# A change to a kernel

A Trainium2 kernel in raw Bass. Each change is traced through the code before it is run; then its result is given, and at the end why.

## The inputs

From the reference program:

~~~python
D_MODEL = 1024
BATCH = 1
SEQ = 512
DEPTH = 1
HEAD_DIM = 64
SCALE = HEAD_DIM ** -0.5
EPS = 1e-6
NEG = -1e30
DIL_PAIRS = ((128, 1), (512, 4), (2048, 16))
N_DIL_GROUPS = len(DIL_PAIRS)
HEADS_A = 8
WIDTH_A = N_DIL_GROUPS * HEADS_A * HEAD_DIM
OUT_A = HEADS_A * HEAD_DIM
ROT_DIM_A = HEAD_DIM // 4
THETA_PARTIAL = 500000.0
HEADS_B_Q = 8
HEADS_B_KV = 2
WIDTH_B_Q = HEADS_B_Q * HEAD_DIM
WIDTH_B_KV = HEADS_B_KV * HEAD_DIM
OUT_B = WIDTH_B_Q
Q_BLOCK = 128
GRID_W = 64
THETA_AXIAL = 10000.0
N_BRANCHES = 2
IN_COLS = 3 * WIDTH_A + WIDTH_B_Q + 2 * WIDTH_B_KV + N_BRANCHES * D_MODEL
N_EXPERTS = 32
TOP_K = 4
D_FF = 1024
SWIGLU_LIMIT = 7.0
SWIGLU_ALPHA = 1.702
EXPERT_BLOCK = 128
DEPTH_2 = 2
CHUNK = 64
NEG_INF = -1e30
N_BRANCH = 3
BR_WIDTH = 512
SGU_BLOCK = 128
SGU_GROUPS = 8
SGU_GROUP_DIM = BR_WIDTH // SGU_GROUPS
MLA_HEADS = 8
MLA_NOPE = 64
MLA_ROPE = 32
MLA_V = 64
MLA_QK = MLA_NOPE + MLA_ROPE
MLA_Q_RANK = 256
MLA_KV_RANK = 128
ROPE_BASE = 10000.0
def setup_inputs(seed=0):
    out = dict(first_inputs(seed))
    for name, value in second_inputs(seed + 1).items():
        if name != "x":
            out[name + "_2"] = value
    return out
def setup_inputs(seed=0):
    import zlib
    import numpy as np
    out = dict(_drawn_inputs(seed))
    spreads = {}
    factors = {'b_gate': 6.055,
     'kn_a': 4.745,
     'qn_b': 3.036,
     'b_gate_up': 3.193,
     'b_down': 3.562,
     'sgu_ln_b_2': 5.314,
     'mla_q_norm_g_2': 5.081,
     'mla_kv_norm_g_2': 3.425}
    for name, (base, spread) in spreads.items():
        noise = np.random.default_rng([zlib.crc32(name.encode()), seed]).standard_normal(out[name].shape)
        drawn = base * np.exp(spread * noise) if base else spread * noise
        out[name] = __import__('jax').numpy.asarray(drawn.astype(out[name].dtype))
    for name, factor in factors.items():
        out[name] = (out[name] * factor).astype(out[name].dtype)
    return out
~~~

## The kernel

This version passes the check below. Parts that the changes do not touch are left out, as marked.

~~~python
from contextlib import ExitStack
import numpy as np
import concourse.bass as bass
from concourse import mybir
P = 128
S = 512
TT = S // P
D = 1024
E = 64
EPS = 1e-6
NEG = -1e30
ATT_SCALE = E ** -0.5
DILATIONS = ((128, 1), (512, 4), (2048, 16))
GRID_W = 64
NE, TOPK = 32, 4
LIMIT, ALPHA = 7.0, 1.702
BS = 96
LPE = -(-S // BS)
WAYS = 1 << 14
PART = -(-WAYS // BS)
MAXBLK = S * TOPK // BS + NE
# ... lines 22 to 24 left out
I32 = mybir.dt.int32
U32 = mybir.dt.uint32
# ... lines 27 to 58 left out
        ("ident", np.eye(P)), ("ropeA_c", tiled(ca)), ("ropeA_s", tiled(sa)),
# ... lines 60 to 64 left out
        ("iota_p", np.tile(np.arange(P) * PART, (P, 1))), ("slot1", tiled(np.arange(S * TOPK)) + 1),
# ... lines 66 to 80 left out
def build(nc, A, out):
    ctx = ExitStack()
    with ctx:
        consts = constant_parts()
# ... lines 85 to 91 stand in the diff
        for n, a in consts:
            CO[n] = off
            off += a.shape[1]
# ... lines 95 to 97 left out
        MASKA = off
        MW = TT * WIDE
        off += MW // 2
        SC = off
        PTS = SC + 3072
        QST = PTS + 1536
        SM = QST + 1536
        GROW = SM + 1024
        BIG = GROW + 1536
        LB = BIG + 6144
        POST = MASKA
        def v(o, n, p=P, p0=0):
            return AR[p0:p0 + p, o:o + n]
        def v2(o, a, b, p=P, p0=0):
            return AR[p0:p0 + p, o:o + a * b].rearrange("p (a b) -> p a b", a=a)
# ... lines 113 to 116 left out
        ident = v(CO["ident"], P)
        x3 = v2(X, TT, D)
        hT = v2(HT, 8, S)
        Wh = [v2(W, 4, 512), v2(W + 2048, 4, 512)]
        names = ("ident_in x0_in x1_in x2_in x3_in x_nat x_done post_in gains_in const_in mask_in grow_in norm_sq norm_ms norm_sd norm_h tr tr_free "
                 "w0_in w1_in w0_free wb0_in wb1_in mm ev qk_sq qk_ms qk_sd qk_ready "
                 "biased qk sm p_rdy normed pt_rdy pt_free pv o_done "
# ... lines 124 to 138 stand in the diff
            return count + BASE
        def apart(eng, count):
            if not isinstance(count, int):
                eng.sem_inc(SEM["seen"])
        V, AC, G, PE = nc.vector, nc.scalar, nc.gpsimd, nc.tensor
        ENG = {"pe": PE, "act": AC, "dve": V, "pool": G}
        def fence(who, eng, c):
            ENG[who].drain().then_inc(SEM[who + "_done"], 1)
            for other in ("pe", "act", "dve", "pool"):
                if other != who:
                    eng.wait_ge(SEM[other + "_done"], c.of("fence") + 1)
                    apart(eng, c.of("fence") + 1)
            c["fence"] = c.of("fence") + 1
        def sp_after(sp, c):
            for other in ("pe", "act", "dve", "pool"):
                sp.wait_ge(SEM[other + "_done"], c.of("fence"))
                apart(sp, c.of("fence"))
        class Stage:
            def __init__(self, counts, sp=None, pe=None, act=None, dve=None, pool=None, lead=None, fenced=True):
                self.counts = counts
                self.fenced = fenced
                self.lead = lead
                self.of_sp, self.of_pe, self.of_act, self.of_dve, self.of_pool = sp, pe, act, dve, pool
            def done(self, c):
                c.step(self.counts)
            def sp(self, sp, c):
                if self.fenced:
                    c["fence"] = c.of("fence") + 1
                if self.of_sp:
                    self.of_sp(sp, c)
                self.done(c)
            def pe(self, pe, c):
                if self.fenced:
                    fence("pe", pe, c)
                if self.of_pe:
                    self.of_pe(pe, c)
                self.done(c)
            def act(self, act, c):
                if self.fenced:
                    fence("act", act, c)
                if self.of_act:
                    self.of_act(act, c)
                self.done(c)
            def dve(self, dve, c):
                if self.fenced:
                    fence("dve", dve, c)
                if self.of_dve:
                    self.of_dve(dve, c)
                self.done(c)
            def pool(self, pool, c):
                if self.fenced:
                    fence("pool", pool, c)
                if self.of_pool:
                    self.of_pool(pool, c)
                self.done(c)
# ... lines 194 to 203 left out
        def tr_out(eng, who, c, k, dst, cnt, m=P):
            eng.wait_ge(SEM["tr"], up(c.of("tr") + k + 1))
# ... lines 206 to 209 left out
            if who == "act":
                AC.activation(dst, src, ACT.Copy).then_inc(SEM["tr_free"], 1)
            else:
                V.tensor_copy(dst, src).then_inc(SEM["tr_free"], 1)
        def dense_sp(sp, c, k, src, plain=0, quartered=0, done=None):
            D_, F = c.of("D") + plain, c.of("F") + quartered
            M = c.of("M") + (plain if done is None else done)
            for h in range(2):
# ... lines 218 to 226 left out
                sp.dma_start(dst, s_).then_inc(SEM["w0_in" if h == 0 else "w1_in"], 16)
        def dense_pe(pe, c, k, lhsT, kt, ncols, before=None, moving=None, early=None):
            T, L = c.of("T") + k, c.of("L") + k
            for h in range(2):
                pe.wait_ge(SEM["w0_in" if h == 0 else "w1_in"], 16 * L + 16)
# ... lines 232 to 257 left out
        class Quarters:
# ... lines 259 to 277 left out
            def mix(self, dve, c, f, n=512, some=(0, 1, 2, 3)):
                L, F, w = c.of("L") + f, c.of("F") + f, n // 2
                for i in some:
                    name, x, y, last_use = (("T1", "B12", "B11", 3), ("T2", "B22", "T1", 4),
                                            ("T3", "B22", "B12", 6), ("T4", "B21", "T2", 7))[i]
                    dve.wait_ge(SEM["w0_in" if i == 0 else "w1_in"], 16 * L + 16)
# ... lines 284 to 327 left out
            def act(self, act, c, k, f, i, n=512, across=False):
                T, F, w = c.of("T") + k, c.of("F") + f, 256 if across else n // 2
                bank, after, read = ((0, 1, 3), (2, 3, 1), (0, 4, 2), (0, 6, 0))[i]
# ... lines 331 to 333 left out
            def dve(self, dve, c, k, f, i, dst, n=512, across=False):
# ... lines 335 to 341 left out
                bank, after, put = ((1, 2, 1), (2, 5, 3), (None, 6, 4), (3, 7, 4))[i]
# ... lines 343 to 353 left out
        NORM = {"norm_sq": 4, "norm_ms": 4, "norm_sd": 4, "norm_h": 4, "grow": 1, "tr": 8}
        class Norm:
# ... lines 356 to 378 left out
            def scale(self, dve, c, tt):
# ... lines 380 to 397 left out
        def first_norm():
            def act_(act, c):
# ... lines 400 to 406 left out
            def dve_(dve, c):
# ... lines 408 to 417 left out
        def rotate(dst, src, tc, ts, nh, nb, half, paired=False):
# ... lines 419 to 436 left out
        def qk_tile(k, cfg, prev, next_n=512):
# ... lines 438 to 456 left out
            def act_(act, c):
# ... lines 458 to 494 left out
            def dve_(dve, c):
                for tt in range(TT):
# ... lines 497 to 516 left out
                    nb, half, tc, ts = cfg["rope"]
# ... lines 518 to 548 left out
        def constants():
            def sp_(sp, c):
                for tt in range(TT):
                    sp.dma_start(x3[:, tt], A["x"][0].rearrange("(u r) d -> r u d", r=4)[tt]).then_inc(SEM[f"x{tt}_in"], 16)
                norm_mix.lead(sp, c)
                sp.dma_start(v(CON, P), A["consts"][:, 0:P]).then_inc(SEM["ident_in"], 16)
                heads_1.lead(sp, c)
                sp.dma_start(v(CON + P, NCONST - P), A["consts"][:, P:NCONST]).then_inc(SEM["const_in"], 16)
                sp.dma_start(v(GAINS, 512), A["qk_gains"].partition_broadcast(P)).then_inc(SEM["gains_in"], 16)
                sp.dma_start(v(MASKA, MW // 2).bitcast(BF16), A["masks"]).then_inc(SEM["mask_in"], 16)
            return Stage({}, sp=sp_)
        def project_first():
# ... lines 561 to 601 left out
            def sp_(sp, c):
                sp.wait_ge(SEM["norm_h"], up(4))
                sp.dma_start(x3, A["x"][0].rearrange("(t p) d -> p t d", p=P)).then_inc(SEM["x_nat"], 16)
                for i in range(1, 6):
                    dense_sp(sp, c.inside(i, QKC), 0, lambda h: rows(w_in, 8, h, i * 512, 512))
                dense_sp(sp, c, 6, lambda h: rows(w_in, 8, h, 4608, 512), quartered=6)
                dense_sp(sp, c, 7, lambda h: rows(w_in, 8, h, 5120, 256), quartered=7)
                for i in range(3):
                    dense_sp(sp, c, 8 + i, lambda h: rows(w_in, 8, h, i * 512 + 3072, 512), plain=i, quartered=8)
# ... lines 611 to 614 left out
        def attention(a):
# ... lines 616 to 618 left out
            tiles_of = [a["W"](i) // P for i in range(TT)]
# ... lines 620 to 696 left out
            def act_(act, c):
# ... lines 698 to 718 left out
            def dve_(dve, c):
# ... lines 720 to 732 left out
                    V.tensor_scalar(stat(0, u, 0, 2), stat(2, u, 0, 2), -a["scale"], None, ALU.mult).then_inc(SEM["sm"], 1)
# ... lines 734 to 798 left out
        def transpose_stage(items):
# ... lines 800 to 813 left out
            def dve_(dve, c):
# ... lines 815 to 826 left out
        def merge_stage(base, WB, GS, nbr, yT, w_branch, w_gate, gate_bias, gb_at, Q, early=None):
# ... lines 828 to 844 left out
            def sp_(sp, c0):
                sp_after(sp, c0)
                sp.dma_start(v(gb_at, nbr * D), gate_bias(c0).partition_broadcast(P)).then_inc(SEM["gb_in"], 16)
                for n in range(0, 2):
                    c = c0.inside(n, KC)
                    for b in range(nbr):
                        if n or b > over:
                            dense_sp(sp, c, b, gate_weights(c0, n, b), quartered=of_gates(n, b), done=-n * nbr)
                        if n or b >= over:
                            sp.wait_ge(SEM["mm"], up(4 * (c.of("M") + b)))
                            branch_weights(sp, c0, n, b)
# ... lines 856 to 886 left out
            def act_(act, c0):
                for n in range(0, 2):
                    c = c0.inside(n, KC)
                    for b in range(nbr):
                        def sig(tt):
                            act.wait_ge(SEM["sig_in"], up(c.of("sig") + 4 * b + tt + 1))
                            g = v(gate_at(n, b, tt), 512)
                            AC.activation(g, g, ACT.Sigmoid).then_inc(SEM["sig_out"], 1)
# ... lines 895 to 917 left out
            def dve_(dve, c0):
# ... lines 919 to 924 left out
                dve.wait_ge(SEM["gb_in"], 16 * c0.of("gb") + 16)
                for n in range(0, 2):
                    c = c0.inside(n, KC)
                    for b in range(nbr):
                        def result(i):
                            Q(c).dve(dve, c, b + of_gates(n, b), of_gates(n, b), i, v2(GS, TT, 512))
                        def logits(tt):
                            g = v(GS + 512 * tt, 512)
                            V.tensor_tensor(g, g, v(gb_at + b * D + n * 512, 512), ALU.add).then_inc(SEM["sig_in"], 1)
# ... lines 934 to 962 left out
        def out_products(mT, turn_last, w_out):
            def lead(sp, c0):
                dense_sp(sp, c0, 0, lambda h: rows(w_out(c0), 8, h, 0, 512))
            def sp_(sp, c0):
                dense_sp(sp, c0, 1, lambda h: rows(w_out(c0), 8, h, 512, 512), plain=1)
# ... lines 968 to 976 left out
        def out_stage(mT, turn_last, w_out):
            lead, sp0, pe0 = out_products(mT, turn_last, w_out)
            def sp_(sp, c):
                sp0(sp, c)
# ... lines 981 to 986 stand in the diff
            def dve_(dve, c0):
                dve.wait_ge(SEM["x_nat"], 16)
# ... lines 989 to 996 left out
            def act_(act, c):
# ... lines 998 to 1003 left out
            def pe_(pe, c):
# ... lines 1005 to 1013 left out
                pe.wait_ge(SEM["slot_in"], 48)
# ... lines 1015 to 1018 left out
                norm_ffn.turn(pe, c, 3)
                logits(2)
# ... lines 1021 to 1042 stand in the diff
            G.indirect_dma_start(out=v(XG, D), out_offset=None, in_=H2D,
                                 in_offset=bass.IndirectOffsetOnAxis(ap=v(TOK, 1).bitcast(U32), axis=0),
                                 bounds_check=S - 1, oob_is_err=False).then_inc(SEM["gathered"], 16)
        def router_stage():
# ... lines 1047 to 1053 left out
            Gm = v2(R + 1536, TT, NE)
            addrf = v(R + 1664, 16)
            addr = v(R + 1696, 16).bitcast(I32)
            at_b = v(R + 1776, 16).bitcast(I32)
            row_f, blk_f = v(R + 1808, 16), v(R + 1824, 16)
# ... lines 1059 to 1070 stand in the diff
                PE.matmul(PS[:, 1, 0:128], v(CO["before"], P), v(NOM + NE, 128), start=False, stop=True, skip_group_check=True)
                for q in range(3):
                    last = PE.matmul(PS[:, 1, 64 + NE * q:160], v(CO["ones"], P), v(NOM + NE, 96 - NE * q), start=False, stop=True,
                                     skip_group_check=True)
# ... lines 1075 to 1086 stand in the diff
                    last = PE.matmul(PS[:, 0, 0:LISTS], rows_at[:, a_], slots[:, a_].rearrange("p b e -> p (b e)"),
                                     start=(a_ == 0), stop=(a_ == 15))
                last.then_inc(SEM["listed"], 1)
                pe.wait_ge(SEM["column_rdy"], up(1))
# ... lines 1091 to 1107 stand in the diff
                    V.tensor_tensor(lg[:, tt], PS[:, tt, 0:NE], brow, ALU.add)
                    V.drain()
                    V.max(mx[:, tt], lg[:, tt])
# ... lines 1111 to 1123 left out
                V.tensor_reduce(v(R + 1800, 4), e4, AX.X, ALU.add)
                V.drain()
                V.reciprocal(v(R + 1800, 4), v(R + 1800, 4))
                V.drain()
# ... lines 1128 to 1133 stand in the diff
                dve.wait_ge(SEM["pos_mm"], up(1))
                V.tensor_scalar(posd, PS[:, 1, 0:TT * NE].rearrange("p (t e) -> p t e", t=TT), float(PART), None, ALU.mult)
                V.drain()
# ... lines 1137 to 1150 left out
                    V.scalar_tensor_tensor(v(R + 1856 + 16 * b, 16), blk_f, float(b), v(CO["slot1"], 16), ALU.is_equal, ALU.mult)
# ... lines 1152 to 1154 left out
                for tt in range(TT):
                    V.tensor_tensor(rows_at[:, 4 * tt:4 * tt + 4], v(CO["iota_p"], P).unsqueeze(1).to_broadcast([P, 4, P]),
                                    row_f[:, 4 * tt:4 * tt + 4].unsqueeze(2).to_broadcast([P, 4, P]), ALU.is_equal)
                    V.drain().then_inc(SEM["addr_rdy"], 1)
                cnt, nb, cum = v(TAB, NE), v(TAB + 32, NE), v(TAB + 64, NE)
# ... lines 1160 to 1164 left out
                of, few, row = v(FOUND + 4, 1), v(FOUND + 5, 1), v(FOUND + 6, 1)
                V.tensor_copy(cnt, PS[:, 1, 128:160])
                V.tensor_scalar(row, v(CO["slot1"], 1), -1.0, 0.25, ALU.add, ALU.mult)
# ... lines 1168 to 1201 left out
                V.tensor_copy(v(ALLR, LISTS).bitcast(I32), v(R + 512, LISTS))
                V.drain()
                V.tensor_scalar(v(ALLT, LISTS).bitcast(I32), v(ALLR, LISTS).bitcast(I32), 2, None, ALU.logical_shift_right)
                V.drain()
# ... lines 1206 to 1217 stand in the diff
                G.drain()
                pool.wait_ge(SEM["h2_out"], 16)
                gather(pool, 1)
            return Stage({}, sp=sp_, pe=pe_, act=act_, dve=dve_, pool=pool_, lead=lead, fenced=False)
        GU_, GV_ = HT + 3072, W + 3072
        RSC, BCUR = W + 2561, W + 2564
# ... lines 1224 to 1230 left out
        def expert_stage():
            xg, y = v(XG, D), v(Y_, D)
            xT = v2(XT, 8, P)
            aT = v2(AT_, 8, P)
            rsc, tok = (v(o, 1).bitcast(I32) for o in (RSC, TOK))
            def column(at, col):
# ... lines 1237 to 1251 stand in the diff
                        sp.wait_ge(SEM["ch_free"], up(free))
# ... lines 1253 to 1261 stand in the diff
                    pe.wait_ge(SEM["gathered"], 16 * n)
                    apart(pe, 16 * n)
                    for q in range(8):
                        last = PE.transpose(PS[:, 4 + q // 4, (q % 4) * P:(q % 4 + 1) * P], xg[:, q * P:(q + 1) * P], ident)
# ... lines 1266 to 1278 stand in the diff
                    def products(h, ks):
                        for k in ks:
                            for s in range(2):
                                last = PE.matmul(PS[HB * s:HB * (s + 1), 4 + h], xT[:, k, 0:HB], gate_up(2 * h + s, k),
# ... lines 1283 to 1307 left out
                    def down(more):
                        pe.wait_ge(SEM["y_rdy"], up(j))
                        apart(pe, j)
                        for f in range(8):
                            if f % 2 == 0:
                                arrived(4 + f // 2)
                            if f % 4 == 0:
                                pe.wait_ge(SEM["act_rdy"], up(2 * j + 1 + f // 4))
# ... lines 1316 to 1339 left out
                        gather_T(j + 2)
                        down(more)
                    with pe.If(few > 0):
# ... lines 1343 to 1357 stand in the diff
                        apart(act, 2 * j + h + 1)
                        AC.activation(v(SG_, 512), v(GS_, 512), ACT.Sigmoid, scale=ALPHA).then_inc(SEM["sig_g"], 1)
                    def rows_ready():
                        act.wait_ge(SEM["ch_free"], up(12 * j + 24))
                        apart(act, 12 * j + 24)
                        act.wait_ge(SEM["rows_out"], up(j))
                        apart(act, j)
                    def rows_of_block(more):
# ... lines 1366 to 1377 left out
                        if more:
                            for g in range(4):
                                last = AC.activation(v(Y_ + 256 * g, 256, QB, HB), PS[QB * g:QB * (g + 1), 7 - g // 2, 0:256], ACT.Copy)
                        last.then_inc(SEM["y_rdy"], 1)
                    with act.If(few > 0):
# ... lines 1383 to 1405 stand in the diff
                            return v(BCUR + o + 4 * h, 4).unsqueeze(2).to_broadcast([P, 4, P])
                        dve.wait_ge(SEM["gu_rdy"], up(2 * j + h + 1))
                        apart(dve, 2 * j + h + 1)
# ... lines 1409 to 1415 left out
                        V.scalar_tensor_tensor(v(US_, 512), v(US_, 512), 1.0, v(GS_, 512), ALU.add, ALU.mult)
                        V.drain()
                        dve.wait_ge(SEM["sig_g"], up(2 * j + h + 1))
# ... lines 1419 to 1474 stand in the diff
                        norm_pre.scale(dve, c, tt - 1)
                norm_pre.mean(dve, c, TT - 1)
                norm_pre.scale(dve, c, TT - 1)
            def act_(act, c):
                for tt in range(TT):
                    norm_pre.square(act, c, tt)
                    norm_pre.root(act, c, tt)
# ... lines 1482 to 1488 stand in the diff
                    sp.wait_ge(SEM["x_done"], up(8 + tt + 1))
                    sp.dma_start(out[0, tt * P:(tt + 1) * P], x3[:, tt]).then_inc(SEM["x_out"], 16)
                sp.wait_ge(SEM["x_out"], 64)
# ... lines 1492 to 1498 left out
        def fast_hT(k0, cols, across=(), normed=False):
            def lead(sp, c):
                dense_sp(sp, c, k0, lambda h: rows(w2(c), 8, h, *cols[0]))
            def sp_(sp, c, some=None):
                for k in some or range(1, len(cols)):
                    dense_sp(sp, c, k0 + k, lambda h: rows(w2(c), 8, h, *cols[k]), quartered=k)
# ... lines 1505 to 1507 left out
            def act_(act, c, k, *parts):
                for i in parts:
                    q2(c).act(act, c, k, k, i, cols[k][1], k in across)
            def dve_(dve, c, k, dst, *parts):
# ... lines 1512 to 1516 left out
        def sgu_stage():
# ... lines 1518 to 1520 left out
            def sp_(sp, c):
                sp.wait_ge(SEM["norm_h"], up(c.of("norm_h")))
                l = c.of("layer")
                sp.dma_start(v(POST, D), A["post_g_2"][bass.ds(l, 1)].rearrange("o w -> (o w)").partition_broadcast(P)).then_inc(
                    SEM["post_in"], 16)
                if l == 0:
                    norm_pre.lead(sp, c)
                sp.dma_start(v2(WS, 8, P), A["sgu_w_T"][bass.ds(l, 1)].rearrange("o s g t -> s (o g) t")).then_inc(SEM["ws_in"], 16)
                sp.dma_start(v(ROW, 1024), A["sgu_ln"][bass.ds(l, 1)].rearrange("o w -> (o w)").partition_broadcast(P)).then_inc(SEM["ws_in"], 16)
                sp.dma_start(v(SM + 32, 8), A["sgu_b_T"][bass.ds(l, 1)].rearrange("o t g -> t (o g)")).then_inc(SEM["ws_in"], 16)
                sp0(sp, c)
# ... lines 1532 to 1539 left out
            def act_(act, c):
# ... lines 1541 to 1553 left out
                AC.activation(st[:, 4:8], st[:, 4:8], ACT.Sqrt).then_inc(SEM["ln_sd"], 1)
# ... lines 1555 to 1561 left out
            def dve_(dve, c):
# ... lines 1563 to 1611 left out
        def latent_stages():
# ... lines 1613 to 1617 left out
            def sp_(sp, c):
                sp_after(sp, c)
                sp.dma_start(v2(UQ, 2, 768), uq(c).rearrange("(k p) n -> p k n", p=P)).then_inc(SEM["mla_in"], 16)
                sp.dma_start(v(UKV, 1024), ukv(c)).then_inc(SEM["mla_in"], 16)
                sp.dma_start(v(LROW, 384), A["mla_norms"][bass.ds(c.of("layer"), 1)].rearrange("o w -> (o w)").partition_broadcast(P)).then_inc(
                    SEM["bdown_in"], 16)
                sp0(sp, c)
            def act_(act, c):
# ... lines 1626 to 1635 left out
                AC.activation(st, st, ACT.Sqrt).then_inc(SEM["lat_sd"], 1)
# ... lines 1637 to 1647 left out
            def dve_(dve, c):
# ... lines 1649 to 1767 left out
        def chunk_stages():
            c0s = 1952 + 512
            lead, sp0, pe_, act0, dve0 = fast_hT(0, [(c0s, 512), (c0s + 512, 512), (c0s + 1024, 512)], across=(0, 1))
            def sp_(sp, c):
                sp_after(sp, c)
                rows_of(sp, c, (0,))
                sp0(sp, c, (1,))
                rows_of(sp, c, (1,))
                src = w2(c).rearrange("(k p) n -> p k n", p=P)[:, :, bass.ds(4512, 512)]
                sp.dma_start(v2(GATE_W, 8, 512), src).then_inc(SEM["fill_w"], 16)
                sp.dma_start(v(GATE_B, 512), A["gate_b_2"][bass.ds(c.of("layer"), 1)].rearrange("o w -> (o w)")[0:512].partition_broadcast(P)).then_inc(
                    SEM["fill_w"], 16)
                sp0(sp, c, (2,))
            def act_(act, c):
                act0(act, c, 0, 0, 1, 2)
                for tt in range(TT):
                    AC.activation(v(SC + 512 * tt, 512), v(YC + 512 * tt, 512), ACT.Sigmoid).then_inc(SEM["z_sig"], 1)
# ... lines 1785 to 1787 left out
            def dve_(dve, c):
# ... lines 1789 to 1804 left out
            def biases(pool, c0, pairs=(2, 3)):
                for p in pairs:
# ... lines 1807 to 1813 left out
                    G.drain()
                    for s in range(2):
                        G.memset(v(bias_at(p, s) + 448, 64, 64), NEG)
                    G.drain().then_inc(SEM["biased"], 1)
# ... lines 1818 to 1832 left out
            gate_fill = {"tiles": (0, 1, 2, 3), "units": ((0, 3), (4, 7), (8, 11), (12, 15)), "counts": {"fw": 2},
                         "ready": lambda pe, c: pe.wait_ge(SEM["fill_w"], 16 * c.of("fw") + 32),
# ... lines 1835 to 1842 left out
        def out_post_stage(mT, turn_last, w_out, YO):
# ... lines 1844 to 1847 left out
            def sp_(sp, c):
                products_sp(sp, c)
            def act_(act, c):
                more = c.of("layer") == 0
                for n in range(2):
                    for tt in range(TT):
# ... lines 1854 to 1856 left out
                        if n:
                            act.wait_ge(SEM["post_ms"], up(c.of("post_ms") + tt + 1))
                            AC.activation(st[:, tt:tt + 1], st[:, tt:tt + 1], ACT.Sqrt).then_inc(SEM["post_sd"], 1)
# ... lines 1860 to 1866 left out
            def dve_(dve, c):
                more = c.of("layer") == 0
                dve.wait_ge(SEM["post_in"], 16 * c.of("layer") + 16)
                for n in range(2):
                    for tt in range(TT):
                        s_ = st[:, tt:tt + 1]
                        dve.wait_ge(SEM["post_sq"], up(c.of("post_sq") + 4 * n + tt + 1))
                        if n:
                            V.tensor_tensor(s_, sq[:, tt:tt + 1], sq[:, 4 + tt:5 + tt], ALU.add)
                            V.drain()
                            V.tensor_scalar(s_, s_, 1.0 / D, EPS, ALU.mult, ALU.add).then_inc(SEM["post_ms"], 1)
                        V.tensor_tensor(yo[:, tt, n * 512:(n + 1) * 512], PS[:, tt], v(POST + 512 * n, 512), ALU.mult).then_inc(SEM["ev"], 1)
                        if n:
# ... lines 1880 to 1882 left out
                            V.scalar_tensor_tensor(x3[:, tt], yo[:, tt], s_, x3[:, tt], ALU.mult, ALU.add).then_inc(SEM["x_done"], 1)
# ... lines 1884 to 1888 left out
        norm_mix = Norm(lambda c: A["norm_mix_g"], lambda c: BIG, lambda act, c, tt: act.wait_ge(SEM[f"x{tt}_in"], 16))
        norm_ffn = Norm(lambda c: A["norm_ffn_g"], lambda c: BIG, lambda act, c, tt: act.wait_ge(SEM["ev"], up(unit(c, 1, tt))))
# ... lines 1891 to 1920 left out
        block = ctx.enter_context(nc.Block())
        @block.sync
        def _(sp):
# ... lines 1924 to 1933 left out
            out_1.lead(sp, c)
            out_1.sp(sp, c)
# ... lines 1936 to 1942 stand in the diff
                gating.sp(sp, cl)
                latents.lead(sp, cl)
# ... lines 1945 to 2092 left out
def kernel(**inputs):
# ... lines 2094 to 2097 left out
    A = {k: nc.dram_tensor(f"in_{k}", a.shape, mybir.dt.from_np(a.dtype), kind="ExternalInput").ap() for k, a in m.items()}
# ... lines 2099 to 2102 left out
~~~

## The check

Each version is built for the chip and then run in the instruction-level simulator with its race detector on. The run must end, and the outputs must be finite and agree with the reference within bounds. A version can fail by a data race, a semaphore race, a deadlock, NaN or inf, wrong values, a read of memory that it has not written, or a refusal by the build. The simulator fills memory that was never written with NaN and refuses most reads of bytes that still belong to an earlier tile. The race detector takes semaphore waits and drains, with what follows from them, as order. Queue order serves between TensorE's matmuls and transposes, except in the row-tile case below; on another engine it does not order a compute instruction's write after an earlier compute instruction's read, whatever the distance. It also counts as data races, when nothing orders them, two engines on one PSUM bank and 32-partition quadrant, reads included; two matmuls from different row tiles of one tiling mode into one bank and quadrant; and two Pool instructions in which different Q7 cores both read or both write the same 16 partitions, the cores being counted from each operand's start partition. A wait on an engine's compute instruction covers its earlier compute instructions. Most reads of SBUF or PSUM bytes last written under another tensor's name are refused, padding included.

## Change 1, to the kernel above

~~~diff
--- before.py
+++ after.py
@@ -85,7 +85,7 @@
         AR = ctx.enter_context(nc.sbuf_tensor("arena", [P, 53200], F32))
         PS = ctx.enter_context(nc.psum_tensor("banks", [P, 8, 512], F32))
         H2D = nc.dram_tensor("h2_rows", [S, D], F32, kind="Internal").ap()
-        YD = nc.dram_tensor("expert_rows", [S * TOPK, D], F32, kind="Internal").ap()
+        XD = nc.dram_tensor("x_sums", [S, D], F32, kind="Internal").ap()
         X, HT, W, CON = 0, 4096, 8192, 12288
         off = CON
         CO = {}
@@ -124,15 +124,16 @@
                  "gb_in sig_in sig_out applied "
                  "h2_out logit_mm top_rdy top_exp sel_rdy pos_mm addr_rdy listed gathered gmat_rdy table_rdy "
                  "slot_in ch0 ch1 ch2 ch3 ch4 ch5 ch6 ch7 ch_free xt xt_free gu_rdy gu_out act_g sig_g act_rdy rows_out "
-                 "y_rdy rsc_rdy tok_rdy scattered all_out bdown_in comb0 comb1 comb2 comb3 gt_rdy bias_added fin_mm x_out "
+                 "y_rdy rsc_rdy tok_rdy scattered all_out bdown_in comb0 comb1 comb2 comb3 gt_rdy x_out "
                  "column_rdy gt_mm row_mm ws_in ws_rdy sgu_mm sgu_seen mla_in raised_mm raised_ev sgu_in ln_sd lat_ms lat_sd lat_rdy "
                  "bias_rows0 bias_rows1 seen post_sq post_ms post_sd "
                  "part_mm part_out mixed_w mixed_h v_sum lat_sq z_sig "
+                 "sums_in gate_rows gates_listed gates_out sel_made comb_mm "
                  "fill_w fill_mm z_out "
                  "pe_done act_done dve_done pool_done").split()
         SEM = {n: ctx.enter_context(nc.semaphore(n)) for n in names}
         BASE = 16
-        FROM_ZERO = set("fill_w ident_in mla_in x0_in x1_in x2_in x3_in x_nat post_in gains_in const_in mask_in grow_in w0_in w1_in wb0_in wb1_in h2_out gb_in gathered slot_in ch0 ch1 ch2 "
+        FROM_ZERO = set("sums_in fill_w ident_in mla_in x0_in x1_in x2_in x3_in x_nat post_in gains_in const_in mask_in grow_in w0_in w1_in wb0_in wb1_in h2_out gb_in gathered slot_in ch0 ch1 ch2 "
                         "ch3 ch4 ch5 ch6 ch7 scattered bdown_in comb0 comb1 comb2 comb3 x_out ws_in bias_rows0 "
                         "bias_rows1 seen pe_done act_done dve_done pool_done".split())
         def up(count):
@@ -981,6 +982,7 @@
                 sp.wait_ge(SEM["mm"], up(made(c, 1, TT - 1)))
                 for u in range(1, 8):
                     weights_in(sp, u, lambda w, i: w[0, i])
+                sp.dma_start(v(Y_, D, NE, BS), A["b_down"]).then_inc(SEM["bdown_in"], 16)
                 sp.wait_ge(SEM["norm_h"], up(c.of("norm_h") + 4))
                 sp.dma_start(H2D.rearrange("(t p) d -> p t d", p=P), norm_ffn.hb(c)).then_inc(SEM["h2_out"], 16)
                 sp.wait_ge(SEM["h2_out"], 16)
@@ -1021,22 +1023,19 @@
                 logits(3)
             return Stage({"T": 2, "L": 2, "M": 2, "D": 2, **NORM}, sp=sp_, pe=pe_, dve=dve_, act=act_, lead=lead, fenced=False)
         R = SC
-        GATES, GT, BT = R + 2560, R + 2624, R + 3200
+        GATES, BT = R + 2560, R + 3200
         WR = R + 3712
         TAB = QST
         FOUND = TAB + 224 + NE * LPE
-        XG, XT, AT_, Y_, GS_, US_, SG_ = HT, HT + 1024, HT + 2048, W, W + 1024, W + 1536, W + 2048
+        XG, XT, AT_, GS_, US_, SG_ = HT, HT + 1024, HT + 2048, W + 1024, W + 1536, W + 2048
+        Y_, SEL, GLIST, TOKF = (BIG + 24576 + o for o in (0, 1024, 1536, 1792))
+        SUMS = (4, 6, 0, 2)
         LISTS = LPE * NE
-        BD = MASKA
         ALLR, ALLT, TOK = W + 2640, W + 2640 + LPE * NE, W + 2600
-        BE, BCOL, FEW, NBLK = SM + 64, SM + 128, SM + 192, SM + 256
+        BE, BCOL, FEW, LAST = SM + 64, SM + 128, SM + 192, SM + 256
         def weights_in(sp, u, of):
             to, src = (v(BIG + 4096 * u, 4096), of(A["w_up"], u)) if u < 4 else (v(BIG + 2048 * (u + 4), 2048), of(A["w_down"], u - 4))
             sp.dma_start(to, src).then_inc(SEM[f"ch{u}"], 16)
-        def down_biases(tt, bank):
-            for n in range(2):
-                last = PE.matmul(PS[:, bank + n], v(GT + tt * P, P, NE), v(BD + n * 512, 512, NE), start=True, stop=True)
-            last.then_inc(SEM["fin_mm"], 1)
         def gather(pool, n):
             pool.wait_ge(SEM["tok_rdy"], up(n))
             apart(pool, n)
@@ -1059,12 +1058,13 @@
             rows_at = v2(W, 16, P)
             slots = v3(HT + 1024, 16, LPE, NE)
             brow = v(R + 1728, NE)
+            gate_rows = v2(PTS, 16, BS)
+            per_slot = v(R + 2576, 16)
             gates = v2(GATES, TT, 4)
             def lead(sp, c):
                 sp.dma_start(v2(WR, 8, NE), A["w_router"].rearrange("(k p) e -> p k e", p=P)).then_inc(SEM["slot_in"], 16)
                 sp.dma_start(brow, A["b_router"].partition_broadcast(P)).then_inc(SEM["slot_in"], 16)
                 sp.dma_start(v(BT, 512), A["b_gate_up_T"]).then_inc(SEM["slot_in"], 16)
-                sp.dma_start(v(BD, D, NE), A["b_down"]).then_inc(SEM["bdown_in"], 16)
             def pe_(pe, c):
                 pe.wait_ge(SEM["sel_rdy"], up(1))
                 PE.matmul(PS[:, 1, 0:160], v(CO["ones"], P), v(NOM, 160), start=True, stop=True)
@@ -1075,12 +1075,8 @@
                 last.then_inc(SEM["pos_mm"], 1)
                 pe.wait_ge(SEM["gmat_rdy"], up(1))
                 for tt in range(TT):
-                    last = PE.transpose(PS[0:NE, 3, tt * P:(tt + 1) * P], Gm[:, tt], ident)
+                    last = PE.matmul(PS[BS:P, 3, tt * P:(tt + 1) * P], Gm[:, tt], ident, start=True, stop=True, tile_position=(0, BS))
                 last.then_inc(SEM["gt_mm"], 1)
-                pe.wait_ge(SEM["gt_rdy"], up(1))
-                pe.wait_ge(SEM["bdown_in"], 16)
-                down_biases(0, 4)
-                down_biases(1, 6)
                 for a_ in range(16):
                     if a_ % 4 == 0:
                         pe.wait_ge(SEM["addr_rdy"], up(a_ // 4 + 1))
@@ -1091,17 +1087,26 @@
                 for q, col in enumerate((FOUND, FOUND + 4, FOUND + 5)):
                     last = PE.matmul(PS[0:1, 1, 64 * q:64 * q + 64], v(col, 1), ident[:, 0:64], start=True, stop=True)
                 last.then_inc(SEM["row_mm"], 1)
-                down_biases(2, 2)
-                pe.wait_ge(SEM["table_rdy"], up(1))
-                down_biases(3, 0)
+                for a_ in range(16):
+                    if a_ % 4 == 0:
+                        pe.wait_ge(SEM["gate_rows"], up(a_ // 4 + 1))
+                    last = PE.matmul(PS[0:BS, 2, 0:LISTS], gate_rows[:, a_], slots[:, a_].rearrange("p b e -> p (b e)"),
+                                     start=(a_ == 0), stop=(a_ == 15))
+                last.then_inc(SEM["gates_listed"], 1)
             def act_(act, c):
                 act.wait_ge(SEM["top_rdy"], up(1))
                 AC.activation(e4, e4, ACT.Exp).then_inc(SEM["top_exp"], 1)
                 act.wait_ge(SEM["gt_mm"], up(1))
-                AC.activation(v(GT, S, NE), PS[0:NE, 3], ACT.Copy).then_inc(SEM["gt_rdy"], 1)
+                AC.activation(v(SEL, S, NE, BS), PS[BS:P, 3], ACT.Copy).then_inc(SEM["gt_rdy"], 1)
+                for tt in range(TT):
+                    act.wait_ge(SEM["addr_rdy"], up(tt + 1))
+                    for a_ in range(4 * tt, 4 * tt + 4):
+                        last = AC.activation(gate_rows[:, a_], rows_at[:, a_, 0:BS], ACT.Copy, scale=per_slot[:, a_:a_ + 1])
+                    last.then_inc(SEM["gate_rows"], 1)
             def dve_(dve, c):
                 dve.wait_ge(SEM["slot_in"], 48)
                 V.memset(v(NOM, NE), 0.0)
+                V.reciprocal(v(R + 2592, 16), v(CO["slot1"], 16))
                 oh4 = v3(R + 256, TT, 4, NE)
                 for tt in range(TT):
                     dve.wait_ge(SEM["logit_mm"], up(tt + 1))
@@ -1128,6 +1133,7 @@
                 V.tensor_tensor(gates, e4, v(R + 1800, 4).unsqueeze(2).to_broadcast([P, TT, 4]), ALU.mult)
                 V.drain()
                 V.tensor_tensor(tmp, oh, v(GATES, 16).unsqueeze(2).to_broadcast([P, 16, NE]), ALU.mult)
+                V.tensor_tensor(per_slot, v(GATES, 16), v(R + 2592, 16), ALU.mult)
                 V.drain()
                 V.tensor_reduce(Gm, v3(R + 896, TT, 4, NE).rearrange("p t k e -> p t e k"), AX.X, ALU.add)
                 V.drain().then_inc(SEM["gmat_rdy"], 1)
@@ -1206,12 +1212,16 @@
                 V.tensor_copy(v(TOK, 1).bitcast(I32), v(ALLT, 1).bitcast(I32)).then_inc(SEM["tok_rdy"], 1)
                 dve.wait_ge(SEM["row_mm"], up(1))
                 V.tensor_copy(v(BE, 192, 1).bitcast(I32), PS[0:1, 1, 0:192])
-                V.tensor_copy(v(NBLK, 1, 1).bitcast(I32), cum[0:1, NE - 1:NE])
+                V.tensor_scalar(v(LAST, 1, 1).bitcast(I32), cum[0:1, NE - 1:NE], -1.0, None, ALU.add)
                 V.drain().then_inc(SEM["table_rdy"], 1)
+                dve.wait_ge(SEM["gates_listed"], up(1))
+                V.tensor_copy(v(GLIST, LISTS, BS), PS[0:BS, 2, 0:LISTS])
+                V.drain().then_inc(SEM["gates_out"], 1)
             def sp_(sp, c):
                 sp.wait_ge(SEM["tr"], up(c.of("tr")))
                 for u in range(0, 1):
                     weights_in(sp, u, lambda w, i: w[0, i])
+                sp.dma_start(XD.rearrange("(t p) d -> p t d", p=P), x3).then_inc(SEM["sums_in"], 16)
             def pool_(pool, c):
                 pool.wait_ge(SEM["logit_mm"], up(4))
                 G.memset(v(XG, D), 0.0)
@@ -1237,15 +1247,15 @@
                 return AR[:, bass.ds(col + at, 1)].bitcast(I32)
             J = MAXBLK + 2
             HB, QB = P // 2, P // 4
-            def nblocks(eng):
-                return eng.value_load(v(NBLK, 1, 1).bitcast(I32), min_val=1, max_val=MAXBLK)
+            def last_block(eng):
+                return eng.value_load(v(LAST, 1, 1).bitcast(I32), min_val=NE - 1, max_val=MAXBLK - 1)
             def entry(eng, at, j, hi):
                 return eng.value_load(AR[0:1, bass.ds(j + at, 1)].bitcast(I32), min_val=0, max_val=hi)
             def sp_(sp, c):
                 sp.wait_ge(SEM["table_rdy"], up(1))
                 norm_pre.lead(sp, c)
-                nb = nblocks(sp)
-                with sp.Fori(1, nb) as j:
+                final = last_block(sp)
+                with sp.Fori(1, final + 1) as j:
                     e = entry(sp, BE, j, NE - 1)
                     for u in range(8):
                         free = 12 * j + (2 * u + 2 if u < 4 else u + 5)
@@ -1253,9 +1263,15 @@
                         apart(sp, free)
                         weights_in(sp, u, lambda w, i: w[bass.ds(e, 1), i].rearrange("o p n -> p (o n)"))
                 sp.wait_ge(SEM["all_out"], up(1))
+                for tt in range(TT):
+                    sp.dma_start(x3[:, tt], XD[tt * P:(tt + 1) * P, :]).then_inc(SEM[f"comb{tt}"], 16)
+                sp.wait_ge(SEM["act_rdy"], up(2 * final + 2))
+                apart(sp, 2 * final + 2)
+                sp.wait_ge(SEM["gathered"], 16 * final + 32)
+                apart(sp, 16 * final + 32)
             def pe_(pe, c):
                 pe.wait_ge(SEM["table_rdy"], up(1))
-                nb = nblocks(pe)
+                final = last_block(pe)
                 for _ in range(12):
                     PE.nop().then_inc(SEM["ch_free"], 1)
                 def gather_T(n, free=0):
@@ -1266,13 +1282,13 @@
                         if q == 0 and free:
                             last.then_inc(SEM["ch_free"], free)
                     last.then_inc(SEM["xt"], 1)
-                pe.wait_ge(SEM["bias_added"], up(2))
                 gather_T(1)
-                pe.wait_ge(SEM["bias_added"], up(4))
-                with pe.Fori(0, nb) as j:
+                pe.wait_ge(SEM["gt_rdy"], up(1))
+                pe.wait_ge(SEM["gates_out"], up(1))
+                with pe.Fori(0, final + 1) as j:
+                    few = entry(pe, FEW, j, 1)
                     pe.wait_ge(SEM["xt_free"], up(j + 1))
                     apart(pe, j + 1)
-                    few = entry(pe, FEW, j, 1)
                     def arrived(q):
                         pe.wait_ge(SEM[f"ch{q}"], 16 * j + 16)
                         apart(pe, 16 * j + 16)
@@ -1343,15 +1359,24 @@
                         rows_of_block(False)
                     with pe.Else():
                         rows_of_block(True)
+                pe.wait_ge(SEM["y_rdy"], up(final + 1))
+                apart(pe, final + 1)
+                pe.wait_ge(SEM["bdown_in"], 16)
+                pe.wait_ge(SEM["sel_made"], up(1))
+                for tt in range(TT):
+                    for n in range(2):
+                        last = PE.matmul(PS[:, SUMS[tt] + n], v(SEL + P * tt, P), v(Y_ + 512 * n, 512), start=True, stop=True)
+                    last.then_inc(SEM["comb_mm"], 1)
             def act_(act, c):
                 act.wait_ge(SEM["table_rdy"], up(1))
-                nb = nblocks(act)
+                final = last_block(act)
                 def copy_T(n):
                     act.wait_ge(SEM["xt"], up(n))
                     apart(act, n)
                     AC.activation(v(XT, D), PS[:, 4:6].rearrange("p a b -> p (a b)"), ACT.Copy).then_inc(SEM["xt_free"], 1)
+                act.wait_ge(SEM["gates_listed"], up(1))
                 copy_T(1)
-                with act.Fori(0, nb) as j:
+                with act.Fori(0, final + 1) as j:
                     few = entry(act, FEW, j, 1)
                     def gate(h):
                         act.wait_ge(SEM["act_g"], up(2 * j + h + 1))
@@ -1383,23 +1408,32 @@
                         rows_of_block(False)
                     with act.Else():
                         rows_of_block(True)
+                AC.activation(v(SM + 320, 1), ident[:, 0:1], ACT.Sqrt)
             def dve_(dve, c):
-                nb = nblocks(dve)
-                for tt in range(TT):
-                    dve.wait_ge(SEM["fin_mm"], up(tt + 1))
-                    V.tensor_tensor(x3[:, tt], x3[:, tt], PS[:, (4, 6, 2, 0)[tt]:(4, 6, 2, 0)[tt] + 2].rearrange("p a b -> p (a b)"),
-                                    ALU.add).then_inc(SEM["bias_added"], 1)
+                final = last_block(dve)
                 dve.wait_ge(SEM["gathered"], 16)
                 V.tensor_copy(tok, column(ALLT, entry(dve, BCOL, 1, LISTS - 1))).then_inc(SEM["tok_rdy"], 1)
-                with dve.Fori(0, nb) as j:
+                here_last = entry(dve, BCOL, final, LISTS - 1)
+                V.tensor_copy(v(TOKF, 1, BS), column(ALLT, here_last)[0:BS])
+                V.tensor_copy(v(TOKF + 5, 1, BS), AR[0:BS, bass.ds(here_last + GLIST, 1)])
+                V.drain()
+                for tt in range(TT):
+                    V.tensor_scalar(v(TOKF + 1 + tt, 1, BS), v(TOKF, 1, BS), float(PART), float(-P * PART * tt), ALU.mult, ALU.add)
+                V.drain()
+                for tt in range(TT):
+                    last = V.tensor_scalar(v(SEL + P * tt, P, BS), v(CO["iota_p"], P, BS), v(TOKF + 1 + tt, 1, BS), v(TOKF + 5, 1, BS),
+                                           ALU.is_equal, ALU.mult)
+                last.then_inc(SEM["sel_made"], 1)
+                def block(j, ends):
                     e = entry(dve, BE, j, NE - 1)
-                    here = entry(dve, BCOL, j, LISTS - 1)
-                    after = entry(dve, BCOL, j + 2, LISTS - 1)
                     V.tensor_copy(v(BCUR, 16), dyn(BT + e * 16, 16))
-                    dve.wait_ge(SEM["gathered"], 16 * j + 32)
-                    apart(dve, 16 * j + 32)
-                    V.tensor_copy(tok, column(ALLT, after))
-                    V.drain().then_inc(SEM["tok_rdy"], 1)
+                    if not ends:
+                        here = entry(dve, BCOL, j, LISTS - 1)
+                        after = entry(dve, BCOL, j + 2, LISTS - 1)
+                        dve.wait_ge(SEM["gathered"], 16 * j + 32)
+                        apart(dve, 16 * j + 32)
+                        V.tensor_copy(tok, column(ALLT, after))
+                        V.drain().then_inc(SEM["tok_rdy"], 1)
                     for h in range(2):
                         g, u, s_ = v2(GS_, 4, P), v2(US_, 4, P), v2(SG_, 4, P)
                         def bias(o):
@@ -1419,56 +1453,55 @@
                         apart(dve, 2 * j + h + 1)
                         V.tensor_tensor(v(AT_ + 512 * h, 512), v(US_, 512), v(SG_, 512), ALU.mult)
                         V.drain().then_inc(SEM["act_rdy"], 1)
-                    dve.wait_ge(SEM["rows_out"], up(j))
-                    apart(dve, j)
-                    V.tensor_copy(rsc, column(ALLR, here)).then_inc(SEM["rsc_rdy"], 1)
+                    if not ends:
+                        dve.wait_ge(SEM["rows_out"], up(j))
+                        apart(dve, j)
+                        V.tensor_copy(rsc, column(ALLT, here))
+                        dve.wait_ge(SEM["y_rdy"], up(j + 1))
+                        apart(dve, j + 1)
+                        V.tensor_scalar(v(Y_, D, BS), v(Y_, D, BS), AR[0:BS, bass.ds(here + GLIST, 1)], None, ALU.mult)
+                        V.drain().then_inc(SEM["rsc_rdy"], 1)
+                with dve.Fori(0, final) as j:
+                    block(j, False)
+                block(final, True)
             def pool_(pool, c):
                 pool.wait_ge(SEM["table_rdy"], up(1))
-                G.memset(y, 0.0)
+                G.memset(v(Y_, D, BS), 0.0)
                 G.drain()
-                nb = nblocks(pool)
+                final = last_block(pool)
                 def next_rows(n):
                     pool.wait_ge(SEM["xt"], up(n - 1))
                     apart(pool, n - 1)
                     gather(pool, n)
                 def scatter(n):
-                    pool.wait_ge(SEM["y_rdy"], up(n))
-                    apart(pool, n)
                     pool.wait_ge(SEM["rsc_rdy"], up(n))
                     apart(pool, n)
-                    G.indirect_dma_start(out=YD, out_offset=bass.IndirectOffsetOnAxis(ap=rsc.bitcast(U32), axis=0),
-                                         in_=y, in_offset=None,
-                                         bounds_check=S * TOPK - 1, oob_is_err=False).then_inc(SEM["scattered"], 16)
+                    G.indirect_dma_start(out=XD, out_offset=bass.IndirectOffsetOnAxis(ap=rsc.bitcast(U32), axis=0),
+                                         in_=y, in_offset=None, bounds_check=S - 1, oob_is_err=False,
+                                         compute_op=ALU.add).then_inc(SEM["scattered"], 16)
                 def scatter_over(n):
                     pool.wait_ge(SEM["scattered"], 16 * n)
                     apart(pool, 16 * n)
                     pool.sem_inc(SEM["rows_out"])
                 next_rows(2)
                 next_rows(3)
+                pool.wait_ge(SEM["sums_in"], 16)
                 scatter(1)
-                with pool.Fori(1, nb) as j:
+                with pool.Fori(1, final) as j:
                     next_rows(j + 3)
                     scatter_over(j)
                     scatter(j + 1)
-                scatter_over(nb)
+                scatter_over(final)
                 pool.sem_inc(SEM["all_out"])
-                pool.wait_ge(SEM["gathered"], nb * 16 + 32)
-                apart(pool, nb * 16 + 32)
+                pool.wait_ge(SEM["gathered"], final * 16 + 32)
+                apart(pool, final * 16 + 32)
             return Stage({}, sp=sp_, pe=pe_, act=act_, dve=dve_, pool=pool_, fenced=False)
         def combine_stage():
-            def sp_(sp, c):
-                for tt in range(TT):
-                    sp.dma_start(v(BIG + 4096 * tt, 4096),
-                                 YD[tt * 512:(tt + 1) * 512, :].rearrange("(p k) d -> p (k d)", k=4)).then_inc(
-                                     SEM[f"comb{tt}"], 16)
             def dve_(dve, c):
                 for tt in range(TT):
                     dve.wait_ge(SEM[f"comb{tt}"], 16)
-                    for k in range(4):
-                        last = V.scalar_tensor_tensor(x3[:, tt], v(BIG + 4096 * tt + D * k, D), v(GATES + 4 * tt + k, 1),
-                                                      x3[:, tt], ALU.mult, ALU.add)
-                        if k < 3:
-                            V.drain()
+                    dve.wait_ge(SEM["comb_mm"], up(tt + 1))
+                    last = V.tensor_tensor(x3[:, tt], x3[:, tt], PS[:, SUMS[tt]:SUMS[tt] + 2].rearrange("p a b -> p (a b)"), ALU.add)
                     last.then_inc(SEM["x_done"], 1)
                     if tt:
                         norm_pre.mean(dve, c, tt - 1)
@@ -1482,7 +1515,7 @@
                     if tt:
                         norm_pre.copy(act, c, tt - 1)
                 norm_pre.copy(act, c, TT - 1)
-            return Stage(NORM, sp=sp_, dve=dve_, act=act_)
+            return Stage(NORM, dve=dve_, act=act_, fenced=False)
         def output_stage():
             def sp_(sp, c):
                 for tt in range(TT):
@@ -1936,7 +1969,6 @@
             route.sp(sp, c)
             experts.sp(sp, c)
             combine.sp(sp, c)
-            sp_after(sp, c)
             gating.lead(sp, c)
             for layer in range(0, 2):
                 cl = c.inside(layer, per_layer)
~~~

### Trace

1. The diff by hunk.
- DRAM `YD` (2048 rows) becomes `XD` (512 rows). Semaphores change: `fin_mm` and `bias_added` go; `sums_in`, `gate_rows`, `gates_listed`, `gates_out`, `sel_made`, `comb_mm` come, and `sums_in` counts from zero.
- `out_stage` loads `b_down` into partitions 96–127 of `Y_`.
- Layout: `GT` and `BD` go; `Y_, SEL, GLIST, TOKF` sit at BIG+24576 and above; `NBLK` becomes `LAST`.
- Router: `gate_rows = v2(PTS, 16, BS)`, `per_slot` at R+2576, reciprocals at R+2592. Gm is transposed into bank 3, partitions 96–127. A second list product goes to bank 2, then to `GLIST`.
- Expert loops run to `final`. DVE scales Y, Pool scatters with add into `XD`, and the last block plus biases goes through `SEL` on PE.
- Combine adds PSUM `SUMS` banks to reloaded x3, unfenced. One `sp_after` goes.

2. New region. Weight chunks end at BIG+4096·3+4096 = BIG+16384 for u<4 and BIG+2048·11+2048 = BIG+24576 for u=7. `Y_` is BIG+24576..25600, `SEL` ..26112, `GLIST` 192 wide (LPE=6, NE=32) ends 26304, and `TOKF` starts at 26368. No overlap among these. The arena total depends on NCONST and WIDE, which are left out, so no sum can be formed.

3. Router scratch addresses. `R = SC`. `PTS = SC + 3072`, `QST = PTS + 1536`. So `gate_rows` covers SC+3072 to SC+4608 (16·96 = 1536) on all 128 partitions. What else lives there? `BT = R + 3200`, 512 wide: SC+3200..3712. `WR = R + 3712`, 8·32 = 256 wide: SC+3712..3968. Both lie inside `gate_rows`. GATES at 2560..2576, `per_slot` ..2592 and reciprocals ..2608 are clear.

4. Is `WR` dead by then? It feeds the logits, and ACT's first `gate_rows` write waits `addr_rdy`, which follows DVE's waits on all four `logit_mm`. `WR` is finished with.

5. Is `BT` dead by then? It is filled once, in `lead`: `sp.dma_start(v(BT, 512), A["b_gate_up_T"])`, with DVE waiting `slot_in` 48. ACT then runs `AC.activation(gate_rows[:, a_], rows_at[:, a_, 0:BS], ACT.Copy, scale=per_slot[:, a_:a_ + 1])`. For a_=0 it writes SC+3072..3168; a_=1 writes 3168..3264, which enters `BT` at 3200; a_=6 writes 3648..3744, which passes its end at 3712. After group a_=4..7 all 512 columns hold one-hot·gate/slot values.

6. Later reader: in `block(j, ends)`, `V.tensor_copy(v(BCUR, 16), dyn(BT + e * 16, 16))`, for every block, and `bias(o)` feeds BCUR to the gate and up sums. For e=0 the columns SC+3200..3216 are part of a_=1; for e=31 SC+3696..3712 are part of a_=6. No printed line reloads `b_gate_up_T` between. So each expert gets zeros or small gate fractions in place of its 16 bias columns.

7. Is that overlap a race instead? DMA into `BT` ends before `slot_in` 48, DVE waits, and DVE's `addr_rdy` drain follows; ACT waits it. ACT's `gate_rows` increments are waited by PE, whose `gates_listed` is waited by DVE before the expert stage. All accesses are ordered; the values are finite. `b_gate_up` is scaled by 3.193 in the inputs, so the biases are not zero placeholders.

8. List product itself: per_slot = gate·(1/slot1), and `slots` carries slot1 where matched, so bank 2 sums to gate. PE reads `gate_rows` after its four counts. Bank 2's logits were read by DVE before `sel_rdy`. ACT's `copy_T(1)` into HT+1024 waits `gates_listed`, so `slots` is not overwritten early. Closed.

9. Gm product: `lhsT` [128,32], `ident` moving, output at partitions 96–127, column tile 96, as the Trainium skill's TensorE page asks of an output's start partition. It uses all 128 rows, so it is not a separate row tile. ACT copies 96–127 to 96–127. The gt_rdy wait comes before PE's loop.

10. Semaphore counts, `final` at least 31. Scatters: scatter(1), then j=1..final-1 gives scatter(2..final); `scatter_over` raises `rows_out` final times. The last ACT block needs `rows_out` up(final): met. Gathers: 1, 2, 3, then j+3 up to final+2; tokens: 1 from the router, 1 before the loop, final in it, making final+2. PE's `gather_T(j + 2)` at j=final needs 16·(final+2): met.

11. Could DVE's new `y_rdy` wait hang? Block j needs y_rdy j+1 from ACT after PE's down of j, which needs `gathered` j+2. Its token was issued by DVE at j-1 (n=j+2), and Pool's `next_rows` of it waits xt j+1. For j=1: token 3 from block 0, xt 2 from block 0. No cycle appears. The left-out ACT lines cannot be checked further.

12. Y writes: the first ACT write at j=0 follows xt 2, which follows gather 2, issued after Pool's memset drained. Scale waits `y_rdy`, scatter waits `rsc_rdy`, and ACT's next write waits `rows_out`. The accumulating DMAs run one at a time through `scattered`, which the skill's DMA page requires for the same bytes; tokens within one expert's block are distinct.

13. SEL: iota_p steps 171, and the token ·171 minus 128·171·tt is exact in fp32; empty slots have zero gate. Rows 96–127 carry Gm against `b_down`. x3 is reloaded only after `all_out`, and `XD` was filled after `tr` and before scatter via `sums_in`. Combine waits both `comb` and `comb_mm`. Nothing fails here.

14. Weighing: the one certain fault is `gate_rows` covering `BT` while `BCUR` still reads it. It happens on every schedule, fully ordered and finite, so neither the race detector nor the NaN check is expected to fire first. The expected failure is a comparison against the reference with wrong expert biases. The remaining uncertainty is the arena size.

Verdict before the run: it gives wrong values (chance of passing: 5 in 100).

### Result

The version failed with a data race.

~~~text
RaceCondition: Single-core race (core 0)
READ(arena) without proper synchronization with prior op WRITE(arena) which is DVE instruction #1370, but this READ is only synchronized with DVE instructions through #1369.
Prior Instruction I-12072 : DVE TensorCopy out=[dt.float32@arena_set+10756:[[53200, 128], [1, 16]]] in=[dt.float32@arena_set:R[DVE_tmp_12079][[53200, 128], [1, 16]]] 
Current Instruction I-12087 : DVE TensorTensor out=[dt.float32@arena_set+9216:[[53200, 128], [1, 512]]] in=[dt.float32@banks_set:[[4096, 128], [1, 512]], dt.float32@arena_set+10756:[[53200, 128], [1, 4], [0, 128]]] op=AluOpType.add 
~~~

## Trying a fix

`BCUR = W + 2564` is 8192 + 2564 = 10756, which DVE's TensorCopy I-12072 (#1370) writes. TensorTensor I-12087 reads it through `bias(o)` and writes 9216, `GS_`. In `block(j, ends)` the only drain between the two stands after the token copy, under `if not ends`, so `block(final, True)` has none. The wait on `gu_rdy` does not cover DVE's copy, hence order only through #1369. Moving the token lines under that condition set it off. A repair must order the copy before the sums on both paths; a drain directly after it does so. Steps 3 to 6 found a second fault: `gate_rows`, SC+3072..4608, overwrites `BT`, SC+3200..3712, before its last reader. `BT` needs 512 columns untouched until then; the old `BD` place at `MASKA`, freed by the change, offers them.

~~~diff
--- before.py
+++ after.py
@@ -1024,5 +1024,5 @@
             return Stage({"T": 2, "L": 2, "M": 2, "D": 2, **NORM}, sp=sp_, pe=pe_, dve=dve_, act=act_, lead=lead, fenced=False)
         R = SC
-        GATES, BT = R + 2560, R + 3200
+        GATES, BT = R + 2560, MASKA
         WR = R + 3712
         TAB = QST
@@ -1428,4 +1428,5 @@
                     e = entry(dve, BE, j, NE - 1)
                     V.tensor_copy(v(BCUR, 16), dyn(BT + e * 16, 16))
+                    V.drain()
                     if not ends:
                         here = entry(dve, BCOL, j, LISTS - 1)
~~~

The drain completes the `BCUR` copy before either block form reads it and changes no count. `BT` leaves `gate_rows`; the later `POST` load at `MASKA` waits for a `norm_h` that follows the experts. The old `BD` load stood in the same `lead` at the same base, 1024 columns wide, but on 32 partitions only, so a left-out user of the other partitions is the main risk. A further hidden fault in the combine tail is possible; passing is more likely than not. Chance of passing: 76 in 100.

The patched version passed the check.

The run confirms that the two hunks together pass the simulator's check; neither was tested alone, and the patched version was not run on a chip. The drain cures the race. On the loop path it is redundant: that path already had `V.drain().then_inc(SEM["tok_rdy"], 1)` before its sums, so `if ends: V.drain()` should do. That `BT` may stand at `MASKA` on all 128 partitions rests partly on left-out lines; the simulator's run found no conflict there.

## Why change 1 failed

The deciding rule is in the Trainium skill's VectorE page: program order does not make a same-engine read-after-write safe, and stale scalar operands and a stale tail of a just-written tile were measured on trn2. The hazard is therefore real for the chip, though `BCUR` is read here as a broadcast tensor input, which is neither measured case exactly. Whether the `gu_rdy` wait is long enough to hide it here is not run.

Before the change, the drain that raises `tok_rdy` ran in every block and protected the copy as well.

For the second fault the rule is about values, not order: a region may be reused only after the last reader of its old contents. Before the change the router wrote no `gate_rows`, so nothing printed wrote over `BT` between its load and the experts.

The trace in hindsight. No step checked the drains of the last block. Step 6 quoted the `BCUR` copy and named `bias(o)` as its reader, but followed only the source, `BT`. Step 14 then took "fully ordered and finite", which step 7 had shown for the `BT` and `gate_rows` accesses, as a reason that the race detector would not fire first; the order of the `BCUR` copy and its sum had not been checked. The diff showed the answer: the copy stays outside `if not ends:` while the drain moves inside.

The overlap that the trace named is real by its arithmetic, and the patched version does not have it, since `BT` moves to `MASKA`. Its effect alone on the outputs is not run. Step 14 erred in calling it "the one certain fault" and in ranking it first: the race is reported when the bias sum executes, before any output is compared.

To carry over. When a loop body is split so that its last trip skips a branch, list each drain and each wait in that branch and check which accesses outside the branch relied on them for their order.
